# A change to a kernel

A Trainium2 kernel in Tile. Each change is traced through the code before it is run; then its result is given, and at the end why.

## The inputs

From the reference program:

~~~python
D_MODEL = 1024
BATCH = 1
SEQ = 512
DEPTH = 1
CONV_A_CH = 512
CONV_A_WIDTH = 31
CONV_A_LN_EPS = 1e-5
RWKV_HEADS = 8
RWKV_HEAD = 64
RWKV_DIM = RWKV_HEADS * RWKV_HEAD
LORA_W = 64
LORA_A = 64
LORA_G = 128
RWKV_GN_EPS = 64e-5
LRU_DIM = 1024
LRU_HEADS = 8
LRU_BLOCK = LRU_DIM // LRU_HEADS
LRU_CONV = 4
LRU_C = 8.0
N_EXPERTS = 64
TOP_K = 8
N_GROUPS = 8
TOPK_GROUPS = 4
EXPERT_FF = 256
SHARED_FF = 256
ROUTED_SCALE = 2.5
MOE_BLOCK = 128
NORM_EPS = 1e-6
N_BRANCH = 3
N_MOD = 6
COLS_A = 2 * CONV_A_CH
COLS_B = 3 * RWKV_DIM + LORA_W + LORA_A + LORA_G
COLS_C = 2 * LRU_DIM
COLS_G = N_BRANCH * D_MODEL
IN_COLS = COLS_A + COLS_B + COLS_C + COLS_G
MIX_SPLITS = (COLS_A, COLS_A + COLS_B, COLS_A + COLS_B + COLS_C)
RWKV_SPLITS = (RWKV_DIM, 2 * RWKV_DIM, 3 * RWKV_DIM, 3 * RWKV_DIM + LORA_W,
               3 * RWKV_DIM + LORA_W + LORA_A)
kernel_name = 'adaln_hybrid_conv_rwkv7_rglru_moe'
~~~

## The kernel

This version passes the check below. Parts that the changes do not touch are left out, as marked.

~~~python
import math
from contextlib import ExitStack
import concourse.bass as bass
import concourse.tile as tile
from concourse import mybir
from concourse.bass import ds
from concourse._compat import with_exitstack
F32 = mybir.dt.float32
F32R = mybir.dt.float32r
BF = mybir.dt.bfloat16
I32 = mybir.dt.int32
AF = mybir.ActivationFunctionType
OP = mybir.AluOpType
AX = mybir.AxisListType
PSUM = bass.MemoryType.PSUM
DRAM = bass.MemoryType.DRAM
IOA = bass.IndirectOffsetOnAxis
P = 128
D = 1024
S = 512
KT = D // P
TT = S // P
CH = 64
NCH = S // CH
E = 64
RW0, CV0, LR0, GT0 = 1024, 0, 2816, 4864
DEC = math.exp(-0.5)
NORM_EPS = 1e-6
@with_exitstack
def trunk(ctx, tc, x, c, ada_w, ada_b, norm1, norm2, w_in, conv_a_w, conv_a_b, ln_a_g, ln_a_b,
          proj_a, mu_b, w0, w_up, a0, a_up, g_up, k_k, k_a, r_k, gn_b_g, gn_b_b, proj_b,
          conv_c_w, conv_c_b, lru_wa, lru_ba, lru_wx, lru_bx, lru_lambda, proj_c, w_out,
          router_w, router_bias, exp_w1, exp_w3, exp_w2, sh_w1, sh_w3, sh_w2, final_norm, out,
          dbg=None):
    nc = tc.nc
    V, A, G, T = nc.vector, nc.scalar, nc.gpsimd, nc.tensor
    dbg = dbg or {}
    x, out = x[0], out[0]
    ada_w, w_in, proj_a, proj_b, proj_c, w_out = (a[0] for a in (ada_w, w_in, proj_a, proj_b, proj_c, w_out))
    keep = ctx.enter_context(tc.tile_pool(name="keep", bufs=1))
    dram = ctx.enter_context(tc.tile_pool(name="dram", bufs=1, space=DRAM))
    def split(hi, lo, src, lo_engine=None):
        A.activation(hi, src, AF.Copy)
        (lo_engine or V).tensor_tensor(lo, src, hi.bitcast(F32), op=OP.subtract)
    def mm3(ps, l, r, first, last):
        T.matmul(ps, l[0], r[0], start=first, stop=False)
        T.matmul(ps, l[1], r[0], start=False, stop=False)
        T.matmul(ps, l[0], r[1], start=False, stop=last)
    iota = keep.tile([P, P], F32, name="iota")
    G.iota(iota, pattern=[[1, P]], base=0, channel_multiplier=0, allow_small_or_imprecise_dtypes=True)
    iop = keep.tile([P, 1], F32, name="iop")
    G.iota(iop, pattern=[[0, 1]], base=0, channel_multiplier=1, allow_small_or_imprecise_dtypes=True)
    ident = keep.tile([P, P], F32, name="ident")
    V.tensor_scalar(ident, iota, iop, None, op0=OP.is_equal)
    ones = keep.tile([P, P], F32, name="ones")
    V.memset(ones, 1.0)
    mhalf = keep.tile([P, 1], F32, name="mhalf")
    V.memset(mhalf, -0.5)
    def rsq(t):
        G.tensor_tensor(t, t, mhalf.to_broadcast(list(t.shape)), op=OP.pow)
    def rsqw(t):
        A.activation(t, t, AF.Sqrt)
        V.reciprocal(t, t)
    modr = dram.tile([4, D], F32, name="modr")
    h2d = dram.tile([S + P, D], F32, name="h2d")
    acc = dram.tile([S + P, D], F32, name="acc")
    x1d = dram.tile([S, D], F32, name="x1d")
    table = dram.tile([P * 4 * E, 2], F32, name="table")
    mix = ctx.enter_context(ExitStack())
    wp = mix.enter_context(tc.tile_pool(name="wp", bufs=1))
    zst = ExitStack()
    psi_close = ExitStack()
    psi = psi_close.enter_context(tc.tile_pool(name="psi", bufs=1, space=PSUM))
    big = zst.enter_context(tc.tile_pool(name="big", bufs=1))
    par, off = big.tile([P, 3, P], F32, name="par"), {}
    hT = (big.tile([P, KT, S], F32R, name="hT_hi"), big.tile([P, KT, S], F32R, name="hT_lo"))
    plist = [("norm1", norm1, 8), ("ab", ada_b[:, :2 * D], 16), ("mu", mu_b, 14), ("w0", w0, 4), ("a0", a0, 4),
# ... lines 78 to 81 left out
    at, groups = 0, 0
    for name, ap, n in plist:
        if at % P + n > P:
            at = (at // P + 1) * P
        off[name] = at
        at += n
    assert at <= 3 * P
# ... lines 89 to 94 left out
    st0 = ExitStack()
    sp = st0.enter_context(tc.tile_pool(name="start", bufs=1))
    ps0 = st0.enter_context(tc.tile_pool(name="ps0", bufs=1, space=PSUM))
    cond = big.tile([P, KT], F32, name="cond")
    A.dma_start(cond, c.rearrange("o (p k) -> p (o k)", p=P))
    A.activation(cond, cond, AF.Silu)
# ... lines 101 to 132 left out
    for k in range(KT):
        pt = ps0.tile([P, S], F32, name="pt", bufs=2)
# ... lines 135 to 143 left out
    for k in range(KT):
        hf = sp.tile([P, S], F32, name="hf", bufs=2)
# ... lines 146 to 150 left out
    def load_w(parts):
        raw = wp.tile([P, KT, 256], F32, name="w_raw", bufs=2)
# ... lines 153 to 165 left out
        ps = psi.tile([P, S], F32, name=name, bufs=2 if name == "ps_in" else 1)
# ... lines 167 to 172 left out
    def pair(pool, n, name):
        return pool.tile([P, n, S], F32R, name=name + "_hi"), pool.tile([P, n, S], F32R, name=name + "_lo")
# ... lines 175 to 178 left out
    rp = rst.enter_context(tc.tile_pool(name="rp", bufs=1))
    lp = rst.enter_context(tc.tile_pool(name="lp", bufs=1))
# ... lines 181 to 186 left out
    V.tensor_tensor(srow, srow, iop, op=OP.add)
# ... lines 188 to 199 left out
        V.tensor_scalar(l2, li, m, None, op0=OP.logical_shift_right)
        V.tensor_scalar(s2, si, m, None, op0=OP.logical_shift_right)
        V.tensor_tensor(lev[:, m], l2, s2, op=OP.is_gt)
        V.tensor_scalar(l2, l2, 1, None, op0=OP.logical_shift_right)
        V.tensor_scalar(s2, s2, 1, None, op0=OP.logical_shift_right)
        V.tensor_tensor(la, l2, s2, op=OP.is_equal)
# ... lines 206 to 213 left out
    V.tensor_tensor(cmean, ident, bmean, op=OP.subtract)
# ... lines 215 to 219 left out
        A.activation(t, ps, AF.Copy, scale=omu[:, i:i + 1])
# ... lines 221 to 237 left out
    UC = 4
    US = UC * CH
# ... lines 240 to 254 left out
    def ps_bank(shape=(UC, P)):
# ... lines 256 to 258 left out
    def each(ps, l, r, start=True, stop=True):
        for i in range(UC):
            T.matmul(ps[:, i], l[:, i], r[:, i], start=start, stop=stop)
    def unit(c, hf):
        par = hf
        tq = slice(hf * US, hf * US + US)
        cq = slice(c * P, (c + 1) * P)
        k, r, v = kr["k", c][:, tq], kr["r", c][:, tq], kr["v", c][:, tq]
        ew = rp.tile([P, 9, US], F32, name="ew")
        sg, a, L, eL, eN, kk, kp, inv, sq = (ew[:, i] for i in range(9))
# ... lines 269 to 275 left out
        V.tensor_tensor(sg, L, sg, op=OP.subtract)
        A.activation(sq, k, AF.Square, scale=col("k_k", c))
        ps = ps_bank((US,))
        T.matmul(ps, bones, sq, start=True, stop=True)
        V.tensor_scalar(inv, ps, 1e-24, None, op0=OP.max)
        A.activation(inv, inv, AF.Ln)
        A.activation(inv, inv, AF.Exp, scale=-0.5)
        A.activation(eL, L, AF.Exp, scale=-DEC)
        A.activation(sg, sg, AF.Exp, scale=-DEC)
        A.activation(eN, L, AF.Exp, scale=DEC)
# ... lines 286 to 289 left out
        V.scalar_tensor_tensor(kp, kp, 1.0, k, op0=OP.add, op1=OP.mult)
        G.tensor_tensor(a, a, kk, op=OP.mult)
# ... lines 292 to 303 left out
        ps = ps_bank((UC, CH))
# ... lines 305 to 308 left out
        ps = ps_bank()
# ... lines 310 to 313 left out
        ps = ps_bank()
# ... lines 315 to 317 left out
        ps = ps_bank((UC, CH))
# ... lines 319 to 328 left out
        ps = ps_bank((UC, CH))
# ... lines 330 to 332 left out
        ps = ps_bank((US,))
        T.matmul(ps, bones, sq, start=True, stop=True)
        bon = rp.tile([P, US], F32, name="bon", bufs=2)
        V.tensor_tensor(bon, ps, v, op=OP.mult)
# ... lines 337 to 339 left out
        ps = ps_bank()
# ... lines 341 to 343 left out
        for m in range(1, 6):
# ... lines 345 to 348 left out
            Y = rp.tile([P, UC, P], F32, name="Y")
            py = ps_bank()
            each(py, Bm, Ti)
            A.activation(Y, py, AF.Copy)
            pt = ps_bank()
# ... lines 354 to 359 left out
        X, Y = rp.tile([P, UC, P], F32, name="X"), rp.tile([P, UC, P], F32, name="Y")
        ps = ps_bank()
        each(ps, Tt, rr)
        A.activation(X, ps, AF.Copy)
        ps = ps_bank()
        each(ps, Bm, X)
        V.tensor_copy(Y, ps)
        ps = ps_bank()
# ... lines 368 to 371 left out
        ps = ps_bank()
# ... lines 373 to 376 left out
        ps = ps_bank()
# ... lines 378 to 381 left out
        ps = ps_bank((UC, CH))
# ... lines 383 to 387 left out
        for i in range(UC):
# ... lines 389 to 392 left out
            else:
                py = ps_bank((CH,))
# ... lines 395 to 408 left out
        gn = rp.tile([P, 3, US], F32, name="gn")
        d, sq, vr = gn[:, 0], gn[:, 1], gn[:, 2]
        ps = ps_bank((US,))
        T.matmul(ps, cmean, y, start=True, stop=True)
        A.activation(d, ps, AF.Copy)
        A.activation(sq, ps, AF.Square)
        ps = ps_bank((US,))
        T.matmul(ps, bmean, sq, start=True, stop=True)
        A.activation(vr, ps, AF.Ln, bias=eps_gn)
        A.activation(vr, vr, AF.Exp, scale=-0.5)
        V.tensor_tensor(d, d, vr, op=OP.mult)
        G.tensor_scalar(d, d, col("gn_g", c), col("gn_b", c), op0=OP.mult, op1=OP.add)
        G.tensor_tensor(d, d, bon, op=OP.add)
        ps = ps_bank((US,))
        T.matmul(ps, lora[:, 1, cq], xg[:, tq], start=True, stop=True)
        V.tensor_tensor(d, d, ps, op=OP.mult)
# ... lines 425 to 429 left out
        for hf in range(2):
# ... lines 431 to 438 left out
        ps = psl.tile([1, 512], F32, name="ps_g", bufs=1)
        T.matmul(ps, ones[:, 0:1], ac, start=True, stop=True)
        V.tensor_tensor(br, ps, br, op=OP.add)
# ... lines 442 to 470 left out
        T.matmul(pvr, om, us, start=(ct == 0), stop=(ct == 3))
# ... lines 472 to 483 left out
    V.tensor_tensor(sc[1], lam, sc[0], op=OP.min)
    A.activation(sc[1], sc[1], AF.Exp)
    V.tensor_scalar(sc[2], sc[1], 1.0, None, op0=OP.add)
    V.tensor_scalar(sc[3], sc[2], -1.0, None, op0=OP.add)
    A.activation(sc[2], sc[2], AF.Ln)
    V.tensor_scalar(sc[4], sc[3], 0.0, None, op0=OP.is_equal)
    V.tensor_tensor(sc[5], sc[3], sc[4], op=OP.add)
    V.tensor_tensor(sc[2], sc[2], sc[4], op=OP.add)
    V.reciprocal(sc[5], sc[5])
    V.tensor_tensor(sc[2], sc[2], sc[5], op=OP.mult)
    V.tensor_tensor(sc[1], sc[1], sc[2], op=OP.mult)
    V.tensor_scalar(sc[0], sc[0], 0.0, None, op0=OP.max)
    V.tensor_tensor(sc[0], sc[0], sc[1], op=OP.add)
    c8 = lp.tile([P, 8], F32, name="c8")
    V.tensor_scalar(c8, sc[0], -8.0, None, op0=OP.mult)
    for j in range(4):
# ... lines 500 to 504 left out
        for h in range(2):
# ... lines 506 to 508 left out
            A.activation(xp[:, 3:], pcx[h], AF.Copy)
# ... lines 510 to 513 left out
            wl = lp.tile([P, 2, P], F32, name="wl", bufs=2)
            nc.sync.dma_start(wl[:, 0], lru_wa[0, i])
            nc.sync.dma_start(wl[:, 1], lru_wx[0, i])
            ga, gx = lp.tile([P, S], F32, name="ga", tag="w0"), lp.tile([P, S], F32, name="gx", tag="w1")
            for dst, z, b in ((ga, 0, "lba"), (gx, 1, "lbx")):
                ps = psl.tile([P, S], F32, name="ps_g", bufs=1)
                T.matmul(ps, wl[:, z], xc, start=True, stop=True)
                A.activation(dst, ps, AF.Sigmoid, bias=col(b, i))
# ... lines 522 to 526 left out
            A.activation(la_, ga, AF.Square)
            V.scalar_tensor_tensor(th, la_, 1.0, th, op0=OP.add, op1=OP.mult)
            A.activation(th, th, AF.Sqrt, scale=2.0 ** 100)
            V.scalar_tensor_tensor(xc, th, 2.0 ** -50, xc, op0=OP.mult, op1=OP.mult)
            hh = gx
            V.tensor_tensor_scan(hh, ga, xc, 0.0, op0=OP.mult, op1=OP.add)
# ... lines 533 to 546 stand in the diff
    for i in range(16):
        zr = mp.tile([P, S], F32, name="zr", bufs=2)
        nc.sync.dma_start(zr, zd[i])
# ... lines 550 to 556 stand in the diff
        sgs = {}
        for b in range(3):
            pgs = in_cols(GT0 + b * D + j * 256)
            for h in range(2):
                sgs[b, h] = mp.tile([P, S], F32, name=f"sgs{b}{h}")
                A.activation(sgs[b, h], pgs[h], AF.Sigmoid)
# ... lines 563 to 569 stand in the diff
                    mm3(ps, (w[h][0][:, k0 + k], w[h][1][:, k0 + k]), (zz[0][:, z0 + k], zz[1][:, z0 + k]), k == 0, k == n - 1)
                if b == 0:
                    V.tensor_tensor(m, ps, sgs[b, h], op=OP.mult)
# ... lines 573 to 734 stand in the diff
    def after_fill(read):
# ... lines 736 to 745 stand in the diff
    V.tensor_scalar(sv[:, 1], cnt, -256.0, 0.0, op0=OP.add, op1=OP.max)
    svf = sv.rearrange("p a e -> p (a e)")
    cls, cum = rt([3, P], "cls"), rt([2, P], "cum")
    V.tensor_scalar(cls[:, 0], svf, 128.5, None, op0=OP.is_gt)
    V.tensor_scalar(cls[:, 2], svf, 0.5, None, op0=OP.is_gt)
    V.tensor_scalar(cls[:, 1], svf, 64.5, None, op0=OP.is_lt)
# ... lines 752 to 754 left out
    nn_, mi = rt([5], "nn_"), rt([2], "mi", I32)
# ... lines 756 to 761 left out
    lf, cl_ = rt([2, P], "lf"), rt([2 * P], "cl_")
    for j in range(2):
        V.scalar_tensor_tensor(lf[:, j], cum[:, j], nn_[:, 3:4], cls[:, j], op0=OP.is_lt, op1=OP.mult)
# ... lines 765 to 768 left out
    V.tensor_tensor_scan(cl_, ones[:, 0:1].to_broadcast([P, 2 * P]), lf.rearrange("p a e -> p (a e)"), 0.0, op0=OP.mult, op1=OP.add)
    V.tensor_copy(nn_[:, 1:2], cl_[:, 2 * P - 1:])
    it, jk2, th = rt([4], "it"), rt([2 * P], "jk2"), rt([1], "th")
    V.scalar_tensor_tensor(jk2[:, :P], cum[:, 0], iop, ones, op0=OP.is_le, op1=OP.mult, accum_out=it[:, 0:1])
    V.scalar_tensor_tensor(jk2[:, :P], cum[:, 1], iop, ones, op0=OP.is_le, op1=OP.mult, accum_out=it[:, 1:2])
    one2 = ones[:, 0:1].to_broadcast([P, 2 * P])
    V.scalar_tensor_tensor(jk2, cl_, iop, one2, op0=OP.is_le, op1=OP.mult, accum_out=it[:, 2:3])
    V.tensor_tensor(th, iop, nn_[:, 2:3], op=OP.subtract)
    V.scalar_tensor_tensor(jk2, cl_, th, one2, op0=OP.is_le, op1=OP.mult, accum_out=it[:, 3:4])
# ... lines 778 to 784 stand in the diff
    v_, b_, r_, c_ = (lv[0:1, j] for j in range(4))
    V.tensor_scalar(v_, ips, 255.0, None, op0=OP.min)
    V.tensor_scalar(b_, v_, 127.5, None, op0=OP.is_gt)
    V.scalar_tensor_tensor(v_, b_, -128.0, v_, op0=OP.mult, op1=OP.add)
    V.tensor_scalar(r_, v_, 63.5, None, op0=OP.is_gt)
    V.scalar_tensor_tensor(v_, r_, -64.0, v_, op0=OP.mult, op1=OP.add)
    V.scalar_tensor_tensor(b_, r_, 2.0, b_, op0=OP.mult, op1=OP.add)
    V.scalar_tensor_tensor(c_, v_, 4.0, b_, op0=OP.mult, op1=OP.add)
    V.memset(items[:, 6], 0)
    iv = items[:, 0:6].rearrange("o (b a) e -> o a b e", a=2)
# ... lines 795 to 800 stand in the diff
        after_fill(nc.sync.dma_start(idc[z * CH:z * CH + CH].bitcast(F32).rearrange("p a x -> p (a x)"), tview[:CH]))
# ... lines 802 to 859 stand in the diff
    for t in xg + xc:
        V.memset(t, 0.0)
# ... lines 862 to 874 stand in the diff
        G.tensor_copy(ia[s], idxw[:, ds(cl, 2)])
        for b in range(n):
            G.indirect_dma_start(out=xg[b], out_offset=None, in_=h2d, in_offset=IOA(ap=ia[s][:, b, 0:1], axis=0),
                                 bounds_check=S - 1, oob_is_err=False)
    def gather_c(row, j):
        s = j % 2
        cl = G.value_load(items[0:1, row + 1, j:j + 1], min_val=0, max_val=4 * E - 1)
        G.tensor_copy(ic[s], idc[:, ds(cl, 1)].rearrange("p c x -> p (c x)"))
        G.indirect_dma_start(out=xc[s], out_offset=None, in_=h2c, in_offset=IOA(ap=ic[s][:, 0:1], axis=0),
                             bounds_check=2 * S - 1, oob_is_err=False)
    def slots(src, shape, name):
        t = ep.tile([P] + shape, I32, name=name, bufs=2)
# ... lines 887 to 921 stand in the diff
                q = slice(h * 512, h * 512 + 512)
                T.matmul(py, hT[0][:, k], wh[4 + k][:, q], start=(k == 0), stop=False)
                T.matmul(py, hT[0][:, k], wl[4 + k][:, q], start=False, stop=False)
                T.matmul(py, hT[1][:, k], wh[4 + k][:, q], start=False, stop=(k == 1))
            if h:
# ... lines 927 to 943 stand in the diff
                T.matmul(ph[z * CH:z * CH + CH, :256], l, rc[j % 2][:, k * 512 + z * 256:k * 512 + z * 256 + 256],
                         start=(k == 0), stop=(k == KT - 1))
        return ph
    def act_c(ph):
        hs, hw = ep.tile([P, 256], F32, name="hsc"), ep.tile([P, 256], F32, name="hwc")
        A.activation(hs[CH:], ph[:CH, :256], AF.Silu)
        V.tensor_tensor(hw[CH:], hs[CH:], ph[CH:, :256], op=OP.mult)
        return hw
    def turn_c(hw):
        p3 = pse.tile([P, 2, P], F32, name="p3")
        for k in range(2):
            T.transpose(p3[:, k, :CH], hw[CH:, k * P:(k + 1) * P], ident[CH:, CH:])
        hc = ep.tile([P, 2, CH], F32, name="hc")
        V.tensor_copy(hc, p3[:, :, :CH])
        return hc
    def down_c(j, sl, hc):
        py = pse.tile([P, 512], F32, name="py", bufs=2)
# ... lines 961 to 974 stand in the diff
        for u in range(4):
            up_a(ph, u)
# ... lines 977 to 1037 stand in the diff
    nc.sync.dma_start(fn, final_norm[None, :].to_broadcast([P, D]))
    gm2 = fp.tile([P, D], F32, name="gm2")
    nc.sync.dma_start(gm2, modr[3:4].to_broadcast([P, D]))
    fs = fp.tile([P, TT], F32, name="fs")
    for t in range(TT):
        xr = fp.tile([P, D], F32, name="xr", bufs=4)
        nc.scalar.dma_start(xr, x1d[t * P:(t + 1) * P])
        m = fp.tile([P, D], F32, name="fm", bufs=4)
        nc.sync.dma_start(m, acc[t * P:(t + 1) * P])
        V.tensor_tensor(m, m, gm2, op=OP.mult)
        V.tensor_tensor(m, m, xr, op=OP.add)
        A.activation(xr, m, AF.Square, accum_out=fs[:, t:t + 1])
        V.tensor_scalar(fs[:, t:t + 1], fs[:, t:t + 1], 1.0 / D, NORM_EPS, op0=OP.mult, op1=OP.add)
        rsq(fs[:, t:t + 1])
        V.scalar_tensor_tensor(m, m, fs[:, t:t + 1], fn, op0=OP.mult, op1=OP.mult)
        nc.sync.dma_start(out[t * P:(t + 1) * P], m)
_INS = ['x', 'c', 'ada_w', 'ada_b', 'norm1', 'norm2', 'w_in', 'conv_a_w', 'conv_a_b', 'ln_a_g', 'ln_a_b', 'proj_a',
        'mu_b', 'w0', 'w_up', 'a0', 'a_up', 'g_up', 'k_k', 'k_a', 'r_k', 'gn_b_g', 'gn_b_b', 'proj_b', 'conv_c_w',
        'conv_c_b', 'lru_wa', 'lru_ba', 'lru_wx', 'lru_bx', 'lru_lambda', 'proj_c', 'w_out', 'router_w',
        'router_bias', 'exp_w1', 'exp_w3', 'exp_w2', 'sh_w1', 'sh_w3', 'sh_w2', 'final_norm']
_OUTS = [((1, 512, 1024), 'float32')]
def kernel(**inputs):
# ... lines 1060 to 1066 left out
    for name in _INS:
        a = _np.ascontiguousarray(inputs[name])
        arrays[f"in_{name}_dram"] = a
        args.append(nc.dram_tensor(f"in_{name}_dram", a.shape, _mybir.dt.from_np(a.dtype), kind="ExternalInput").ap())
    for i, (shape, dtype) in enumerate(_OUTS):
# ... lines 1072 to 1077 left out
~~~

## The check

Each version is built for the chip and then run in the instruction-level simulator with its race detector on. The run must end, and the outputs must be finite and agree with the reference within bounds. A version can fail by a data race, a semaphore race, a deadlock, NaN or inf, wrong values, a read of memory that it has not written, or a refusal by the build. The simulator fills memory that was never written with NaN and refuses most reads of bytes that still belong to an earlier tile. Tile gives a tile its slot at its first write; tiles of one tag take their slots in the order in which the code first writes them, while other ready work may be reordered; a deadlock over slots is found when the kernel is built.

## Change 1, to the kernel above

~~~diff
--- before.py
+++ after.py
@@ -533,14 +533,6 @@
             V.tensor_tensor(hh, hh, yg[h], op=OP.mult)
             nc.sync.dma_start(zd[8 + i], hh)
     rst.close()
-    x1st = ExitStack()
-    xp1 = x1st.enter_context(tc.tile_pool(name="xp1", bufs=1, side="right"))
-    x1 = xp1.tile([P, TT, D], F32, name="x1")
-    bst = ExitStack()
-    bcp = bst.enter_context(tc.tile_pool(name="bcp", bufs=1, side="right"))
-    bc = bcp.tile([P, 3, D], F32, name="bcast")
-    for i in range(3):
-        nc.scalar.dma_start(bc[:, i], modr[i:i + 1].to_broadcast([P, D]))
     mst = ExitStack()
     mp = mst.enter_context(tc.tile_pool(name="mp", bufs=1))
     zz = pair(mp, 16, "z")
@@ -550,7 +542,7 @@
         split(zz[0][:, i], zz[1][:, i], zr)
     psm = mst.enter_context(tc.tile_pool(name="psm", bufs=1, space=PSUM))
     gst = ExitStack()
-    mg = gst.enter_context(tc.tile_pool(name="mgp", bufs=1, side="right")).tile([P, KT, S], F32, name="mg")
+    mT = pair(gst.enter_context(tc.tile_pool(name="mTp", bufs=1, side="right")), KT, "mT")
     pav, pbv, pcv = (a.rearrange("(k p) n -> p k n", p=P) for a in (proj_a, proj_b, proj_c))
     for j in range(4):
         q = slice(j * 256, j * 256 + 256)
@@ -563,7 +555,7 @@
         wab = load_w([pav[:, :, q], pbv[:, :, q]])
         wc = load_w([pcv[:, :, q]])
         for h in range(2):
-            m = mg[:, 2 * j + h]
+            m = mp.tile([P, S], F32, name="m", bufs=2)
             for b, (w, k0, n, z0) in enumerate(((wab, 0, 4, 0), (wab, 4, 4, 4), (wc, 0, 8, 8))):
                 ps = psm.tile([P, S], F32, name="ps_p", bufs=2)
                 for k in range(n):
@@ -573,162 +565,101 @@
                 else:
                     V.tensor_tensor(sgs[b, h], ps, sgs[b, h], op=OP.mult)
                     V.tensor_tensor(m, m, sgs[b, h], op=OP.add)
+            split(mT[0][:, 2 * j + h], mT[1][:, 2 * j + h], m)
     mst.close()
     psi_close.close()
     zst.close()
-    ost = ExitStack()
-    op_ = ost.enter_context(tc.tile_pool(name="op", bufs=1))
-    pso = ost.enter_context(tc.tile_pool(name="pso", bufs=1, space=PSUM))
-    mT = pair(op_, KT, "mT")
-    for k in range(KT):
-        split(mT[0][:, k], mT[1][:, k], mg[:, k])
-    for t in range(TT):
-        nc.sync.dma_start(x1[:, t], x[t * P:(t + 1) * P])
-    for j in range(2):
-        q = slice(j * 512, j * 512 + 512)
-        wo = (op_.tile([P, KT, 512], F32R, name="wo_hi", bufs=2), op_.tile([P, KT, 512], F32R, name="wo_lo", bufs=2))
-        for k in range(KT):
-            wr = op_.tile([P, 512], F32, name="wr", bufs=4)
-            nc.sync.dma_start(wr, w_out[k * P:(k + 1) * P, q])
-            split(wo[0][:, k], wo[1][:, k], wr)
-        for t in range(TT):
-            ps = pso.tile([P, 512], F32, name="ps_o", bufs=4)
-            for k in range(KT):
-                l = (mT[0][:, k, t * P:(t + 1) * P], mT[1][:, k, t * P:(t + 1) * P])
-                mm3(ps, l, (wo[0][:, k], wo[1][:, k]), k == 0, k == KT - 1)
-            tm = op_.tile([P, 512], F32, name="tm", bufs=2)
-            V.tensor_tensor(tm, ps, bc[:, 0, q], op=OP.mult)
-            V.tensor_tensor(x1[:, t, q], x1[:, t, q], tm, op=OP.add)
-    ost.close()
-    gst.close()
     mix.close()
-    if "x1" in dbg:
-        nc.sync.dma_start(dbg["x1"].rearrange("(t p) d -> p t d", p=P), x1)
-    T4, NL = TT, 96
+    NL = 96
     kp = ctx.enter_context(tc.tile_pool(name="kp", bufs=1))
+    h2T = [kp.tile([P, TT, KT, P], F32R, name=n) for n in ("h2T_hi", "h2T_lo")]
+    row, ti = kp.tile([P, TT, 8, 2], F32, name="row"), kp.tile([P, TT, 8], I32, name="ti")
     hst = ExitStack()
     hp = hst.enter_context(tc.tile_pool(name="hp", bufs=1))
     psh = hst.enter_context(tc.tile_pool(name="psh", bufs=1, space=PSUM))
-    zero = hp.tile([P, D], F32, name="zero")
-    V.memset(zero, 0.0)
-    nc.sync.dma_start(acc[S:], zero)
-    nc.sync.dma_start(h2d[S:], zero)
+    ost = ExitStack()
+    op_ = ost.enter_context(tc.tile_pool(name="op", bufs=1, side="right"))
+    pso = ost.enter_context(tc.tile_pool(name="pso", bufs=1, space=PSUM, side="right"))
+    wo = pair(op_, 2 * KT, "wo")
+    for j in range(2):
+        for k in range(KT):
+            wr = op_.tile([P, 512], F32, name="wr", bufs=4)
+            nc.sync.dma_start(wr, w_out[k * P:(k + 1) * P, j * 512:j * 512 + 512])
+            split(wo[0][:, j * KT + k], wo[1][:, j * KT + k], wr)
+    g1, sh2, sc2, n2 = (hp.tile([P, D], F32, name=n) for n in ("g1", "sh2", "sc2", "n2"))
+    for i, t in enumerate((g1, sh2, sc2)):
+        nc.scalar.dma_start(t, modr[i:i + 1].to_broadcast([P, D]))
+    nc.scalar.dma_start(n2, norm2.to_broadcast([P, D]))
+    V.scalar_tensor_tensor(sc2, sc2, 1.0, n2, op0=OP.add, op1=OP.mult)
+    rw = hp.tile([P, KT, E], F32, name="rw")
+    nc.scalar.dma_start(rw, router_w[0].rearrange("(k p) e -> p k e", p=P))
+    rbias = hp.tile([P, E], F32, name="rbias")
+    nc.scalar.dma_start(rbias, router_bias.to_broadcast([P, E]))
+    V.memset(n2, 0.0)
+    nc.scalar.dma_start(acc[S:], n2)
     tb = hp.tile([P, 4 * E, 2], F32, name="tb")
-    V.memset(tb, 0.0)
-    V.tensor_scalar(tb[:, :, 0].bitcast(I32), iop.to_broadcast([P, 4 * E]), float(S), None, op0=OP.add)
-    nc.sync.dma_start(table.rearrange("(p c) x -> p (c x)", p=P), tb.rearrange("p c x -> p (c x)"))
-    rw = hp.tile([P, KT, E], F32, name="rw")
-    nc.sync.dma_start(rw, router_w[0].rearrange("(k p) e -> p k e", p=P))
-    rbias = hp.tile([P, E], F32, name="rbias")
-    nc.sync.dma_start(rbias, router_bias.to_broadcast([P, E]))
-    n2 = hp.tile([P, D], F32, name="n2row")
-    nc.sync.dma_start(n2, norm2.to_broadcast([P, D]))
-    V.scalar_tensor_tensor(bc[:, 2], bc[:, 2], 1.0, n2, op0=OP.add, op1=OP.mult)
-    ss2 = hp.tile([P, TT], F32, name="ss2")
-    h2 = hp.tile([P, TT, D], F32, name="h2")
-    h2T = (hp.tile([P, KT, S], F32R, name="h2T_hi"), hp.tile([P, KT, S], F32R, name="h2T_lo"))
-    plg = psh.tile([P, TT, E], F32, name="plg")
-    for t in range(TT):
-        A.activation(h2[:, t], x1[:, t], AF.Square, accum_out=ss2[:, t:t + 1])
-        V.tensor_scalar(ss2[:, t:t + 1], ss2[:, t:t + 1], 1.0 / D, NORM_EPS, op0=OP.mult, op1=OP.add)
-        rsq(ss2[:, t:t + 1])
-        V.scalar_tensor_tensor(h2[:, t], x1[:, t], ss2[:, t:t + 1], bc[:, 2], op0=OP.mult, op1=OP.mult)
-        V.tensor_tensor(h2[:, t], h2[:, t], bc[:, 1], op=OP.add)
-        nc.sync.dma_start(h2d[t * P:(t + 1) * P], h2[:, t])
-        nc.sync.dma_start(x1d[t * P:(t + 1) * P], x1[:, t])
-        tq = slice(t * P, t * P + P)
-        for g2 in range(2):
-            ps = psh.tile([P, 4, P], F32, name="ps_t", bufs=2)
-            ks = slice(g2 * 4, g2 * 4 + 4)
-            for i in range(4):
-                T.transpose(ps[:, i], h2[:, t, (g2 * 4 + i) * P:(g2 * 4 + i + 1) * P], ident)
-            hf = hp.tile([P, 4, P], F32, name="hf2", bufs=4)
-            V.tensor_copy(hf, ps)
-            split(h2T[0][:, ks, tq], h2T[1][:, ks, tq], hf)
-            for i in range(4):
-                k = g2 * 4 + i
-                T.matmul(plg[:, t], hf[:, i], rw[:, k], start=(k == 0), stop=(k == KT - 1))
-    if "h2" in dbg:
-        nc.sync.dma_start(dbg["h2"].rearrange("(t p) d -> p t d", p=P), h2)
-    def rt(shape, name, dt=F32):
-        return hp.tile([P] + shape, dt, name=name)
-    s = rt([T4, E], "score")
-    A.activation(s, plg, AF.Sigmoid)
-    bi = rt([T4, 8, 8], "biased")
-    V.tensor_tensor(bi.rearrange("p t g e -> p t (g e)"), s, rbias[:, None, :].to_broadcast([P, T4, E]), op=OP.add)
-    top = rt([T4 * 8, 8], "gtop")
-    big_ = bi.rearrange("p t g e -> p (t g) e")
-    for g in range(T4 * 8):
-        V.max(top[:, g], big_[:, g])
-    gs = rt([T4, 8], "gs")
-    V.tensor_tensor(gs.rearrange("p t g -> p (t g)"), top[:, :, 0], top[:, :, 1], op=OP.add)
-    gt, eq, low = rt([T4, 8, 8], "gt"), rt([T4, 8, 8], "eq"), rt([8, 8], "low")
+    G.memset(tb, 0.0)
+    G.tensor_scalar(tb[:, :, 0].bitcast(I32), iop.to_broadcast([P, 4 * E]), float(S), None, op0=OP.add)
+    nc.scalar.dma_start(table.rearrange("(p c) x -> p (c x)", p=P), tb.rearrange("p c x -> p (c x)"))
+    def rt(shape, name, dt=F32, bufs=1):
+        return hp.tile([P] + shape, dt, name=name, bufs=bufs)
     it8 = iota[:, :8]
+    low, ecol = rt([8, 8], "low"), rt([E], "ecol")
     V.tensor_tensor(low, it8[:, None, :].to_broadcast([P, 8, 8]), it8[:, :, None].to_broadcast([P, 8, 8]), op=OP.is_lt)
-    for t in range(T4):
-        other = gs[:, t, None, :].to_broadcast([P, 8, 8])
-        own = gs[:, t, :, None].to_broadcast([P, 8, 8])
-        V.tensor_tensor(gt[:, t], other, own, op=OP.is_gt)
-        V.tensor_tensor(eq[:, t], other, own, op=OP.is_equal)
-        V.tensor_tensor(eq[:, t], eq[:, t], low, op=OP.mult)
-    V.tensor_tensor(gt, gt, eq, op=OP.add)
-    rk, gm, gn = rt([T4, 8], "rk"), rt([T4, 8], "gm"), rt([T4, 8], "gn")
-    V.tensor_reduce(rk, gt, axis=AX.X, op=OP.add)
-    V.tensor_scalar(gm, rk, 3.5, None, op0=OP.is_lt)
-    V.tensor_scalar(gn, gm, 1e30, -1e30, op0=OP.mult, op1=OP.add)
-    mk, rep, t8, M = rt([T4, 8, 8], "mk"), rt([T4, E], "rep"), rt([T4, 8], "t8"), rt([T4, E], "M")
-    for t in range(T4):
-        V.tensor_tensor(mk[:, t], bi[:, t], gm[:, t, :, None].to_broadcast([P, 8, 8]), op=OP.mult)
-        V.tensor_tensor(mk[:, t], mk[:, t], gn[:, t, :, None].to_broadcast([P, 8, 8]), op=OP.add)
-    mkf = mk.rearrange("p t g e -> p t (g e)")
-    for t in range(T4):
-        V.max(t8[:, t], mkf[:, t])
-        V.match_replace(out=rep[:, t], in_to_replace=t8[:, t], in_values=mkf[:, t], imm_value=-3e38)
-    V.tensor_scalar(M, rep, -3e38, None, op0=OP.is_equal)
-    Mb = rt([T4, E], "Mb", BF)
-    V.tensor_copy(Mb, M)
-    sel, sm, rs_, W = rt([T4, E], "sel"), rt([T4], "sm"), rt([T4], "rs_"), rt([T4, E], "W")
-    V.tensor_tensor(sel, s, M, op=OP.mult)
-    V.tensor_reduce(sm, sel, axis=AX.X, op=OP.add)
-    V.reciprocal(rs_, sm)
-    for t in range(T4):
-        V.tensor_scalar(W[:, t], sel[:, t], rs_[:, t:t + 1], 2.5, op0=OP.mult, op1=OP.mult)
+    V.tensor_scalar(ecol, iota[:, :E], 4.0, 1.0, op0=OP.mult, op1=OP.add)
     before, ones_b = rt([P], "before", BF), rt([P], "ones_b", BF)
     V.tensor_scalar(before, iota, iop, None, op0=OP.is_gt)
     V.memset(ones_b, 1.0)
-    pps = psh.tile([P, T4, E], F32, name="pos_ps")
-    for t in range(T4):
+    Mb = rt([TT, E], "Mb", BF)
+    filled = []
+    def route(t, plg):
+        s = rt([E], "score", bufs=2)
+        A.activation(s, plg, AF.Sigmoid)
+        bi, top, gs = rt([8, 8], "biased"), rt([8, 8], "gtop"), rt([8], "gs")
+        V.tensor_tensor(bi.rearrange("p g e -> p (g e)"), s, rbias, op=OP.add)
+        for g in range(8):
+            V.max(top[:, g], bi[:, g])
+        V.tensor_tensor(gs, top[:, :, 0], top[:, :, 1], op=OP.add)
+        gt, eq, rk, gm = rt([8, 8], "gt"), rt([8, 8], "eq"), rt([8], "rk"), rt([8], "gm")
+        other, own = gs[:, None, :].to_broadcast([P, 8, 8]), gs[:, :, None].to_broadcast([P, 8, 8])
+        V.tensor_tensor(gt, other, own, op=OP.is_gt)
+        V.tensor_tensor(eq, other, own, op=OP.is_equal)
+        V.tensor_tensor(eq, eq, low, op=OP.mult)
+        V.tensor_tensor(gt, gt, eq, op=OP.add)
+        V.tensor_reduce(rk, gt, axis=AX.X, op=OP.add)
+        V.tensor_scalar(gm, rk, 3.5, -1e30, op0=OP.is_gt, op1=OP.mult)
+        V.tensor_tensor(bi, bi, gm[:, :, None].to_broadcast([P, 8, 8]), op=OP.add)
+        bf = bi.rearrange("p g e -> p (g e)")
+        t8, rep, M = rt([8], "t8"), rt([E], "rep"), rt([E], "M")
+        V.max(t8, bf)
+        V.match_replace(out=rep, in_to_replace=t8, in_values=bf, imm_value=-3e38)
+        V.tensor_scalar(M, rep, -3e38, None, op0=OP.is_equal)
+        V.tensor_copy(Mb[:, t], M)
+        pos = psh.tile([P, E], F32, name="ps_m")
         for v in range(t):
-            T.matmul(pps[:, t], ones_b, Mb[:, v], start=(v == 0), stop=False)
-        T.matmul(pps[:, t], before, Mb[:, t], start=(t == 0), stop=True)
-    cps = psh.tile([P, E], F32, name="cnt_ps")
-    for t in range(T4):
-        T.matmul(cps, ones_b, Mb[:, t], start=(t == 0), stop=(t == T4 - 1))
-    pos, blk, key, ecol = rt([T4, E], "pos"), rt([T4, E], "blk"), rt([T4, E], "key"), rt([E], "ecol")
-    V.tensor_copy(pos, pps)
-    V.tensor_scalar(ecol, iota[:, :E], 4.0, 1.0, op0=OP.mult, op1=OP.add)
-    V.tensor_scalar(blk, pos, 127.5, None, op0=OP.is_gt)
-    for v in (255.5, 383.5):
-        V.scalar_tensor_tensor(blk, pos, v, blk, op0=OP.is_gt, op1=OP.add)
-    V.scalar_tensor_tensor(key, pos, 256.0, ecol[:, None, :].to_broadcast([P, T4, E]), op0=OP.mult, op1=OP.add)
-    V.scalar_tensor_tensor(key, blk, -32767.0, key, op0=OP.mult, op1=OP.add)
-    V.tensor_tensor(key, key, M, op=OP.mult)
-    V.tensor_scalar(key, key, -1.0, None, op0=OP.add)
-    d8, ti = rt([T4, 8], "d8"), rt([T4, 8], "ti", I32)
-    row, jk = rt([T4, 8, 2], "row"), rt([E], "jk")
-    for t in range(T4):
-        V.max(d8[:, t], key[:, t])
-        V.tensor_copy(ti[:, t], d8[:, t])
+            T.matmul(pos, ones_b, Mb[:, v], start=(v == 0), stop=False)
+        T.matmul(pos, before, Mb[:, t], start=(t == 0), stop=True)
+        sel, sm, W = rt([E], "sel"), rt([1], "sm"), rt([E], "W")
+        V.scalar_tensor_tensor(sel, s, 1.0, M, op0=OP.mult, op1=OP.mult, accum_out=sm)
+        V.reciprocal(sm, sm)
+        V.tensor_scalar(W, sel, sm, 2.5, op0=OP.mult, op1=OP.mult)
+        blk, key, d8, jk = rt([E], "blk"), rt([E], "key"), rt([8], "d8"), rt([E], "jk")
+        V.tensor_scalar(blk, pos, 127.5, None, op0=OP.is_gt)
+        for v in (255.5, 383.5):
+            V.scalar_tensor_tensor(blk, pos, v, blk, op0=OP.is_gt, op1=OP.add)
+        V.scalar_tensor_tensor(key, pos, 256.0, ecol, op0=OP.mult, op1=OP.add)
+        V.scalar_tensor_tensor(key, blk, -32767.0, key, op0=OP.mult, op1=OP.add)
+        V.tensor_tensor(key, key, M, op=OP.mult)
+        V.max(d8, key)
+        V.tensor_scalar(ti[:, t], d8, -1.0, None, op0=OP.add)
         V.tensor_scalar(row[:, t, :, 0].bitcast(I32), iop.to_broadcast([P, 8]), 128.0 * t, None, op0=OP.add)
         for j in range(8):
-            V.scalar_tensor_tensor(jk, key[:, t], d8[:, t, j:j + 1], W[:, t], op0=OP.is_equal, op1=OP.mult,
+            V.scalar_tensor_tensor(jk, key, d8[:, j:j + 1], W, op0=OP.is_equal, op1=OP.mult,
                                    accum_out=row[:, t, j, 1:2])
-    filled = []
-    for t in range(T4):
         for j in range(8):
             st = G.indirect_dma_start(out=table, out_offset=IOA(ap=ti[:, t, j:j + 1], axis=0), in_=row[:, t, j],
                                       in_offset=None)
-            if t + j:
+            if filled:
                 tc.declare_no_dep(st.ins, group="table", reason="rows of the table are distinct")
             tc.add_to_no_dep_group("table", st.ins)
             filled.append(st.ins)
@@ -736,10 +667,55 @@
         for w in filled:
             tc.add_manual_dep(read.ins, w.name, mybir.DependencyInfo(mybir.DependencyClass.Sync, mybir.DependencyReason.DATA),
                               reason="the whole table is read")
-    idxw = kp.tile([P, 4 * E + 1, 2], I32, name="idxw")
-    V.memset(idxw[:, 4 * E], S)
-    after_fill(nc.sync.dma_start(idxw[:, :4 * E].bitcast(F32).rearrange("p a x -> p (a x)"),
-                                 table.rearrange("(p c) x -> p (c x)", p=P)))
+    ss2 = hp.tile([P, TT], F32, name="ss2")
+    for t in range(TT):
+        tq = slice(t * P, t * P + P)
+        x1 = hp.tile([P, D], F32, name="x1", bufs=2)
+        nc.sync.dma_start(x1, x[tq])
+        for j in range(2):
+            q = slice(j * 512, j * 512 + 512)
+            ps = pso.tile([P, 512], F32, name="ps_o", bufs=4)
+            for k in range(KT):
+                mm3(ps, (mT[0][:, k, tq], mT[1][:, k, tq]), (wo[0][:, j * KT + k], wo[1][:, j * KT + k]), k == 0, k == KT - 1)
+            tm = hp.tile([P, 512], F32, name="tm", bufs=2)
+            V.tensor_tensor(tm, ps, g1[:, q], op=OP.mult)
+            V.tensor_tensor(x1[:, q], x1[:, q], tm, op=OP.add)
+        nc.sync.dma_start(x1d[tq], x1)
+        if "x1" in dbg:
+            nc.sync.dma_start(dbg["x1"][tq], x1)
+        h2 = hp.tile([P, D], F32, name="h2", bufs=2)
+        A.activation(h2, x1, AF.Square, accum_out=ss2[:, t:t + 1])
+        V.tensor_scalar(ss2[:, t:t + 1], ss2[:, t:t + 1], 1.0 / D, NORM_EPS, op0=OP.mult, op1=OP.add)
+        rsq(ss2[:, t:t + 1])
+        V.scalar_tensor_tensor(h2, x1, ss2[:, t:t + 1], sc2, op0=OP.mult, op1=OP.mult)
+        V.tensor_tensor(h2, h2, sh2, op=OP.add)
+        nc.sync.dma_start(h2d[tq], h2)
+        if "h2" in dbg:
+            nc.sync.dma_start(dbg["h2"][tq], h2)
+        plg = psh.tile([P, E], F32, name="plg")
+        for g2 in range(2):
+            ps = psh.tile([P, 4, P], F32, name="ps_t", bufs=2)
+            ks = slice(g2 * 4, g2 * 4 + 4)
+            for i in range(4):
+                T.transpose(ps[:, i], h2[:, (g2 * 4 + i) * P:(g2 * 4 + i + 1) * P], ident)
+            hf = hp.tile([P, 4, P], F32, name="hf2", bufs=2)
+            A.activation(hf, ps, AF.Copy)
+            split(h2T[0][:, t, ks], h2T[1][:, t, ks], hf)
+            for i in range(4):
+                k = g2 * 4 + i
+                T.matmul(plg, hf[:, i], rw[:, k], start=(k == 0), stop=(k == KT - 1))
+        route(t, plg)
+    ost.close()
+    gst.close()
+    est = ExitStack()
+    ew = est.enter_context(tc.tile_pool(name="ew", bufs=1, side="right"))
+    pse = est.enter_context(tc.tile_pool(name="pse", bufs=1, space=PSUM, side="right"))
+    wh = [ew.tile([P, 1024], F32R, name=f"wh{u}") for u in range(6)]
+    wl = [ew.tile([P, 1024], F32R, name=f"wl{u}") for u in range(6)]
+    ra, rad = [ew.tile([P, 4096], F32, name=f"ra{s}") for s in range(2)], ew.tile([P, 2048], F32, name="rad")
+    cps = psh.tile([P, E], F32, name="ps_m")
+    for t in range(TT):
+        T.matmul(cps, ones_b, Mb[:, t], start=(t == 0), stop=(t == TT - 1))
     cnt, sv = rt([E], "cnt"), rt([2, E], "sv")
     V.tensor_copy(cnt, cps)
     V.tensor_scalar(sv[:, 0], cnt, 256.0, None, op0=OP.min)
@@ -778,7 +754,7 @@
     V.tensor_scalar(th, th, -0.5, None, op0=OP.is_gt)
     V.tensor_tensor(it[:, 3:4], it[:, 3:4], it[:, 0:1], op=OP.subtract)
     V.scalar_tensor_tensor(it[:, 0:1], it[:, 3:4], th, it[:, 0:1], op0=OP.mult, op1=OP.add)
-    ips = psh.tile([1, 3, P], F32, name="it_ps")
+    ips = psh.tile([1, 3, P], F32, name="it_ps", tag="ps_m")
     for j in range(3):
         T.matmul(ips[:, j], it[:, j:j + 1], ident, start=True, stop=True)
     items, lv = kp.tile([1, 7, P], I32, name="items"), rt([4, 3, P], "lv")
@@ -795,6 +771,10 @@
     V.tensor_copy(iv[:, 0], v_)
     V.tensor_copy(iv[:, 1], c_)
     V.tensor_copy(items[:, 6, 0:2], nn_[0:1, 0:2])
+    idxw = kp.tile([P, 4 * E + 1, 2], I32, name="idxw")
+    V.memset(idxw[:, 4 * E], S)
+    after_fill(nc.sync.dma_start(idxw[:, :4 * E].bitcast(F32).rearrange("p a x -> p (a x)"),
+                                 table.rearrange("(p c) x -> p (c x)", p=P)))
     idc = kp.tile([P, 4 * E, 2], I32, name="idc")
     tview = table.rearrange("(p c) x -> p (c x)", p=P)
     for z in range(2):
@@ -802,58 +782,13 @@
     up = rt([1], "up")
     V.tensor_scalar(up, iop, 63.5, None, op0=OP.is_gt)
     V.tensor_scalar(idc[:, :, 0], idc[:, :, 0], 2.0, up, op0=OP.mult, op1=OP.add)
-    swh, sw2h = hp.tile([P, KT, 512], F32R, name="swh"), hp.tile([P, 2, D], F32R, name="sw2h")
-    swl, sw2l = hp.tile([P, KT, 512], F32R, name="swl"), hp.tile([P, 2, D], F32R, name="sw2l")
-    s1v, s3v = (a[0].rearrange("(k p) f -> p k f", p=P) for a in (sh_w1, sh_w3))
-    for i in range(4):
-        ks = slice(2 * i, 2 * i + 2)
-        sw = hp.tile([P, 2, 512], F32, name="sw", bufs=2)
-        nc.sync.dma_start(sw[:, :, :256], s1v[:, ks])
-        nc.sync.dma_start(sw[:, :, 256:], s3v[:, ks])
-        split(swh[:, ks], swl[:, ks], sw)
-    s2v = sh_w2[0].rearrange("(k p) f -> p k f", p=P)
-    for i in range(2):
-        sw = hp.tile([P, 2, 512], F32, name="sw", bufs=2).rearrange("p a b -> p (a b)")
-        nc.sync.dma_start(sw, s2v[:, i])
-        split(sw2h[:, i], sw2l[:, i], sw)
-    for t in range(TT):
-        tq = slice(t * P, t * P + P)
-        ps = psh.tile([P, 512], F32, name="ps_s")
-        for k in range(KT):
-            mm3(ps, (h2T[0][:, k, tq], h2T[1][:, k, tq]), (swh[:, k], swl[:, k]), k == 0, k == KT - 1)
-        hs = hp.tile([P, 256], F32, name="hs", bufs=2)
-        A.activation(hs, ps[:, :256], AF.Silu)
-        V.tensor_tensor(hs, hs, ps[:, 256:], op=OP.mult)
-        pt = psh.tile([P, 2, P], F32, name="ps_t", bufs=2)
-        for k in range(2):
-            T.transpose(pt[:, k], hs[:, k * P:(k + 1) * P], ident)
-        hh, hl = hp.tile([P, 2, P], F32R, name="hsh", bufs=2), hp.tile([P, 2, P], F32R, name="hsl", bufs=2)
-        split(hh, hl, pt)
-        ysh = hp.tile([P, D], F32, name="ysh", bufs=2)
-        for j in range(2):
-            q = slice(j * 512, j * 512 + 512)
-            ps = psh.tile([P, 512], F32, name="ps_s")
-            for k in range(2):
-                mm3(ps, (hh[:, k], hl[:, k]), (sw2h[:, k, q], sw2l[:, k, q]), k == 0, k == 1)
-            if j:
-                A.activation(ysh[:, q], ps, AF.Copy)
-            else:
-                V.tensor_copy(ysh[:, q], ps)
-        nc.sync.dma_start(acc[tq], ysh)
     hst.close()
-    bst.close()
-    x1st.close()
-    est = ExitStack()
-    ep = est.enter_context(tc.tile_pool(name="ep", bufs=1))
-    pse = est.enter_context(tc.tile_pool(name="pse", bufs=1, space=PSUM))
     n_four = nc.values_load(items[0:1, 6, 0:1], min_val=0, max_val=15)
     n_left = nc.values_load(items[0:1, 6, 1:2], min_val=0, max_val=NL)
-    ra, rc = ([ep.tile([P, 6144], F32, name=f"{n}{s}") for s in range(2)] for n in ("ra", "rc"))
-    wh = [ep.tile([P, 1024], F32R, name=f"wh{u}") for u in range(6)]
-    wl = [ep.tile([P, 1024], F32R, name=f"wl{u}") for u in range(6)]
+    ep = est.enter_context(tc.tile_pool(name="ep", bufs=1))
+    psx = est.enter_context(tc.tile_pool(name="psx", bufs=1, space=PSUM))
+    rc, rcd = [ep.tile([P, 4096], F32, name=f"rc{s}") for s in range(2)], ep.tile([P, 2048], F32, name="rcd")
     xg = [ep.tile([P, D], F32, name=f"xg{b}") for b in range(2)]
-    xh = [ep.tile([P, KT, P], F32R, name=f"xh{b}") for b in range(2)]
-    xl = [ep.tile([P, KT, P], F32R, name=f"xl{b}") for b in range(2)]
     ia = [ep.tile([P, 2, 2], I32, name=f"ia{s}") for s in range(2)]
     ic = [ep.tile([P, 2], I32, name=f"ic{s}") for s in range(2)]
     xc = [ep.tile([P, 512], F32, name=f"xc{s}") for s in range(2)]
@@ -862,13 +797,14 @@
     w1v, w3v, w2v = (a[0].rearrange("e (k p) f -> p e k f", p=P) for a in (exp_w1, exp_w3, exp_w2))
     h2c, accc = (t.rearrange("t (a d) -> (t a) d", a=2) for t in (h2d, acc))
     GA, GC, GL = 0, 2, 4
-    def load(raw, row, j):
+    def load_up(raw, row, j):
         e = nc.sync.value_load(items[0:1, row, j:j + 1], min_val=0, max_val=E - 1)
-        up = raw[j % 2][:, :4096].rearrange("p (k f) -> p k f", k=KT)
+        up = raw[j % 2].rearrange("p (k f) -> p k f", k=KT)
         nc.sync.dma_start(up[:, :, :256], w1v[:, ds(e, 1)].rearrange("p e k f -> p (e k) f"))
         nc.sync.dma_start(up[:, :, 256:], w3v[:, ds(e, 1)].rearrange("p e k f -> p (e k) f"))
-        nc.sync.dma_start(raw[j % 2][:, 4096:].rearrange("p (k f) -> p k f", k=2),
-                          w2v[:, ds(e, 1)].rearrange("p e k f -> p (e k) f"))
+    def load_down(raw, row, j):
+        e = nc.sync.value_load(items[0:1, row, j:j + 1], min_val=0, max_val=E - 1)
+        nc.sync.dma_start(raw.rearrange("p (k f) -> p k f", k=2), w2v[:, ds(e, 1)].rearrange("p e k f -> p (e k) f"))
     def gather_a(row, j, n=2):
         s = j % 2
         cl = G.value_load(items[0:1, row + 1, j:j + 1], min_val=0, max_val=4 * E - 1)
@@ -887,35 +823,35 @@
         G.tensor_copy(t, src)
         return t
     def split_a(j, u):
-        split(wh[u], wl[u], ra[j % 2][:, u * 1024:(u + 1) * 1024])
+        split(wh[u], wl[u], ra[j % 2][:, u * 1024:(u + 1) * 1024] if u < 4 else rad[:, (u - 4) * 1024:(u - 3) * 1024])
     def x_a(b, g):
-        pt = pse.tile([P, 4, P], F32, name="pt", bufs=2)
+        pt = psx.tile([P, 4, P], F32, name="pt", bufs=2)
         for k in range(4):
             T.transpose(pt[:, k], xg[b][:, (g * 4 + k) * P:(g * 4 + k + 1) * P], ident)
-        split(xh[b][:, g * 4:g * 4 + 4], xl[b][:, g * 4:g * 4 + 4], pt)
+        split(h2T[0][:, b, g * 4:g * 4 + 4], h2T[1][:, b, g * 4:g * 4 + 4], pt)
     def up_a(ph, u):
         for k in (2 * u, 2 * u + 1):
             q = slice(k % 2 * 512, k % 2 * 512 + 512)
             for b in ph:
-                T.matmul(ph[b], xh[b][:, k], wh[u][:, q], start=(k == 0), stop=False)
-                T.matmul(ph[b], xh[b][:, k], wl[u][:, q], start=False, stop=False)
-                T.matmul(ph[b], xl[b][:, k], wh[u][:, q], start=False, stop=(k == KT - 1))
+                T.matmul(ph[b], h2T[0][:, b, k], wh[u][:, q], start=(k == 0), stop=False)
+                T.matmul(ph[b], h2T[0][:, b, k], wl[u][:, q], start=False, stop=False)
+                T.matmul(ph[b], h2T[1][:, b, k], wh[u][:, q], start=False, stop=(k == KT - 1))
     def ps_up(bs):
-        return {b: pse.tile([P, 512], F32, name="ph", bufs=3) for b in bs}
-    def act_a(sl, b, ph):
-        hs, hw = ep.tile([P, 256], F32, name="hs", bufs=2), ep.tile([P, 256], F32, name="hw", bufs=2)
-        A.activation(hs, ph[b][:, :256], AF.Silu)
-        V.scalar_tensor_tensor(hw, hs, sl[:, b, 1:2].bitcast(F32), ph[b][:, 256:], op0=OP.mult, op1=OP.mult)
+        return {b: pse.tile([P, 512], F32, name="ph", bufs=2) for b in bs}
+    def act_a(ph, w=None):
+        hs, hw = ew.tile([P, 256], F32, name="hs", bufs=2), ew.tile([P, 256], F32, name="hw", bufs=2)
+        A.activation(hs, ph[:, :256], AF.Silu)
+        V.scalar_tensor_tensor(hw, hs, 1.0 if w is None else w.bitcast(F32), ph[:, 256:], op0=OP.mult, op1=OP.mult)
         return hw
     def turn_a(hw):
         p3 = pse.tile([P, 2, P], F32, name="p3")
         for k in range(2):
             T.transpose(p3[:, k], hw[:, k * P:(k + 1) * P], ident)
-        hh, hl = ep.tile([P, 2, P], F32R, name="hh", bufs=2), ep.tile([P, 2, P], F32R, name="hl", bufs=2)
+        hh, hl = ew.tile([P, 2, P], F32R, name="hh", bufs=2), ew.tile([P, 2, P], F32R, name="hl", bufs=2)
         split(hh, hl, p3)
         return hh, hl
-    def down_a(sl, b, hT):
-        y = ep.tile([P, D], F32, name="y", bufs=2)
+    def down_a(hT):
+        y = ew.tile([P, D], F32, name="y", bufs=2)
         for h in range(2):
             py = pse.tile([P, 512], F32, name="py", bufs=2)
             for k in range(2):
@@ -927,17 +863,19 @@
                 V.tensor_copy(y[:, 512:], py)
             else:
                 A.activation(y[:, :512], py, AF.Copy)
-        G.indirect_dma_start(out=acc, out_offset=IOA(ap=sl[:, b, 0:1], axis=0), in_=y, in_offset=None,
+        return y
+    def add_a(y, at):
+        G.indirect_dma_start(out=acc, out_offset=IOA(ap=at, axis=0), in_=y, in_offset=None,
                              compute_op=OP.add, bounds_check=S + P - 1, oob_is_err=True)
     def x_c(j):
-        pt = pse.tile([P, 4, P], F32, name="pt", bufs=2)
+        pt = psx.tile([P, 4, P], F32, name="pt", bufs=2)
         for k in range(4):
             T.transpose(pt[:, k], xc[j % 2][:, k * P:(k + 1) * P], ident)
         xt_ = ep.tile([P, 4, P], F32, name="xct")
         A.activation(xt_, pt, AF.Copy)
         return xt_
     def up_c(j, xt_):
-        ph = pse.tile([P, 512], F32, name="ph", bufs=3)
+        ph = psx.tile([P, 512], F32, name="phc")
         for k in range(KT):
             l = xt_[:, k % 4, k // 4 * CH:k // 4 * CH + CH]
             for z in range(2):
@@ -961,14 +899,14 @@
         for k in range(2):
             for z in range(2):
                 q = 4096 + k * 1024 + z * 512
-                T.matmul(py[z * CH:z * CH + CH], hc[:, k], rc[j % 2][:, q:q + 512], start=(k == 0), stop=(k == 1))
+                T.matmul(py[z * CH:z * CH + CH], hc[:, k], rcd[:, q - 4096:q - 3584], start=(k == 0), stop=(k == 1))
         y = ep.tile([P, 512], F32, name="yc", bufs=2)
         A.activation(y, py, AF.Copy, scale=sl[:, 1:2].bitcast(F32))
         G.indirect_dma_start(out=accc, out_offset=IOA(ap=sl[:, 0:1], axis=0), in_=y, in_offset=None,
                              compute_op=OP.add, bounds_check=2 * (S + P) - 1, oob_is_err=True)
-    def half(j):
-        load(ra, GA, j + 2)
-        load(rc, GC, j + 1)
+    def pair_of_runs(j):
+        load_up(ra, GA, j + 2)
+        load_up(rc, GC, j + 1)
         sa, sc_ = slots(ia[j % 2], [2, 2], "sa"), slots(ic[j % 2], [2], "sc_")
         xt_ = x_c(j)
         ph = ps_up((0, 1))
@@ -977,61 +915,87 @@
             if u < 3:
                 split_a(j + 1, u)
         phc = up_c(j, xt_)
-        hw = [act_a(sa, b, ph) for b in range(2)]
+        hw = [act_a(ph[b], sa[:, b, 1:2]) for b in range(2)]
         split_a(j + 1, 3)
         hT = [turn_a(hw[b]) for b in range(2)]
         hwc = act_c(phc)
         x_a(0, 0)
         hc = turn_c(hwc)
-        down_a(sa, 0, hT[0])
+        add_a(down_a(hT[0]), sa[:, 0, 0:1])
         x_a(0, 1)
-        down_a(sa, 1, hT[1])
+        add_a(down_a(hT[1]), sa[:, 1, 0:1])
         x_a(1, 0)
         x_a(1, 1)
         gather_a(GA, j + 2)
         gather_c(GC, j + 2)
         split_a(j + 1, 4)
         split_a(j + 1, 5)
+        load_down(rad, GA, j + 2)
         down_c(j, sc_, hc)
-    def rest(i):
-        load(ra, GL, i + 2)
+        load_down(rcd, GC, j + 1)
+    def block(i):
+        load_up(ra, GL, i + 2)
         sa = slots(ia[i % 2], [2, 2], "sa")
         ph = ps_up((0,))
         for u in range(4):
             up_a(ph, u)
             if u < 3:
                 split_a(i + 1, u)
-        hw = act_a(sa, 0, ph)
+        hw = act_a(ph[0], sa[:, 0, 1:2])
         split_a(i + 1, 3)
         x_a(0, 0)
         hT = turn_a(hw)
         x_a(0, 1)
         gather_a(GL, i + 2, 1)
-        down_a(sa, 0, hT)
+        add_a(down_a(hT), sa[:, 0, 0:1])
         split_a(i + 1, 4)
         split_a(i + 1, 5)
+        load_down(rad, GL, i + 2)
     with tc.manual_schedule():
+        up = ra[1].rearrange("p (k f) -> p k f", k=KT)
+        nc.sync.dma_start(up[:, :, :256], sh_w1[0].rearrange("(k p) f -> p k f", p=P))
+        nc.sync.dma_start(up[:, :, 256:], sh_w3[0].rearrange("(k p) f -> p k f", p=P))
+        nc.sync.dma_start(rad.rearrange("p (k f) -> p k f", k=2), sh_w2[0].rearrange("(k p) f -> p k f", p=P))
+        for u in range(6):
+            split_a(1, u)
+        load_up(ra, GA, 0)
+        load_down(rad, GA, 0)
+        load_up(rc, GC, 0)
+        load_down(rcd, GC, 0)
         gather_a(GA, 0)
         gather_c(GC, 0)
-        load(ra, GA, 0)
-        load(rc, GC, 0)
-        load(ra, GA, 1)
-        for b in range(2):
-            for g in range(2):
-                x_a(b, g)
+        for t in (0, 2):
+            ph = ps_up((t, t + 1))
+            for u in range(4):
+                up_a(ph, u)
+                if t:
+                    split_a(0, u)
+            hw = [act_a(ph[t]), act_a(ph[t + 1])]
+            if t:
+                x_a(0, 0)
+                x_a(0, 1)
+            else:
+                load_up(ra, GA, 1)
+            hT = [turn_a(hw[b]) for b in range(2)]
+            if t:
+                x_a(1, 0)
+                x_a(1, 1)
+            for b in range(2):
+                nc.sync.dma_start(acc[(t + b) * P:(t + b + 1) * P], down_a(hT[b]))
         gather_a(GA, 1)
         gather_c(GC, 1)
-        for u in range(6):
-            split_a(0, u)
+        split_a(0, 4)
+        split_a(0, 5)
+        load_down(rad, GA, 1)
         with ExitStack() as nest:
             for i in range(15):
                 nest.enter_context(tc.If(n_four > i))
-                half(2 * i)
-                half(2 * i + 1)
+                pair_of_runs(2 * i)
+                pair_of_runs(2 * i + 1)
         with ExitStack() as nest:
             for i in range(NL):
                 nest.enter_context(tc.If(n_left > i))
-                rest(i)
+                block(i)
     est.close()
     fp = ctx.enter_context(tc.tile_pool(name="fp", bufs=1))
     fn = fp.tile([P, D], F32, name="fn")
~~~

### Trace

**Step 1. The diff in order.**
- Hunk 1 drops the right-side pools `xp1` (16 KiB) and `bcp` (12 KiB) with the modr loads.
- Hunks 2-3 replace `mg` by the pair `mT` (32 KiB, right); `m` becomes an `mp` tile with 2 slots, and `split` fills `mT[..][:, 2*j+h]`.
- Hunk 4 rebuilds the output projection, norm and routing per token block. `h2T`, `row`, `ti` go to `kp`; `op` and `pso` go right; `ew` and `pse` open right before `hst.close()`; `ps_m` is shared by `pos`, `cps`, `ips`.
- Hunks 5-6 put `it_ps` on tag `ps_m` and move the `idxw` read later.
- Hunk 7 drops the separate shared expert; `ep` and `psx` open left after `hst.close()`.
- Later hunks split `load` into `load_up` and `load_down`, reuse `h2T` blocks 0 and 1 as the transposed-x buffers, give `rad` and `rcd` one slot each, and run the shared expert inside `manual_schedule`.

**Step 2. mT.** For j=0, h=0 the product sums land in `m`, then `split(mT[0][:, 0], mT[1][:, 0], m)`; j=3, h=1 fills index 7. All 8 indices are written before `mm3` reads `mT[0][:, k, tq]`. Right-side growth is 32 KiB against 16+16+12 removed. `mTp` opens first and `op_` opens above it; `ost.close()` precedes `gst.close()`. The order is proper.

**Step 3. wo and the modulation rows.** `wo` has 16 groups of 512: j=0 writes 0..7, j=1 writes 8..15, read as `j * KT + k`. `g1, sh2, sc2` receive modr rows 0, 1, 2, matching the old `bc[:, 0..2]`. `n2` is read by the `sc2` multiply, then cleared and stored to `acc[S:]`; those are tracked accesses of one tile. The removed `h2d[S:]` store: does anything read those rows? `gather_a` has `bounds_check=S - 1, oob_is_err=False`, and `gather_c` has `2*S - 1`, so rows from 512 on are skipped; `xg` and `xc` are cleared by `V.memset(t, 0.0)`.

**Step 4. Routing arithmetic.** For a masked group `gm = (rk > 3.5) * -1e30`, added to `bi`; a kept group adds 0. The largest eight therefore come from kept groups. `d8` is the maximum of `key` before subtracting 1, then `ti = d8 - 1`. Previously `key` itself had 1 subtracted and `d8` matched it; here `is_equal` compares un-subtracted values on both sides. Values stay below 2^24. `pos` at t=0 has one matmul with start and stop; at t=3, three `ones_b` matmuls then `before`. The weights `W = sel * (1/sm) * 2.5` agree with the old formula. `plg` is in its own bank, so its accumulation over k is not disturbed by the `ps_t` transposes between its matmuls.

**Step 5. Table scatter.** At t=0, j=0, `filled` is empty, so the ordinary dependency on the table's clearing DMA stays; later ones declare no dependency within the group. `after_fill` adds all 32 scatters to both kinds of table read. The `idxw` read only moved. Each block writes its own slice of `row` and `ti`.

**Step 6. Prologue of the expert loop.** `ra[1]` and `rad` take the shared weights; `split_a(1, u)` for u=0..5 fills `wh/wl`. `load_up(ra, GA, 0)` writes `ra[0]`; `load_down(rad, GA, 0)` follows the splits of u=4,5. At t=0, `up_a` uses blocks 0,1 of `h2T`. At t=2 it uses blocks 2,3, and `split_a(0, u)` overwrites `wh[u]` for u=0..3 after its use. `x_a(0, ..)` overwrites block 0 after its last reader at t=0. `down_a` uses `wh[4], wh[5]` before `split_a(0, 4)`. All four acc blocks are stored before accumulating.

**Step 7. Loop trips.** For j=0: `load_up(ra, GA, 2)` goes to `ra[0]`, already split; `split_a(1, 4)` reads `rad` loaded for run 1; then `load_down(rad, GA, 2)`. `rcd` holds run 0 until `down_c(0)`, then run 1. The last trip j=29 has the same order, as does `block(i)`. `q - 4096 : q - 3584` spans 512 columns within 0..2047. No stale operand appears.

**Step 8. SBUF in bytes around the projection.** `kp`: 32768+256+128+3584+2056+2048 = 40840. `hp` visible tiles: rows 16384, `rw`, `rbias`, `tb` 4352, masks and `Mb` 1536, score 512, route tiles about 3008, `ss2` 32, `x1/tm/h2/hf2` 24576, tail tiles including `lv` 6144 about 12704; sum about 63104. Right: 32768+65536+8192 = 106496. placeholder This is tight but not decided. `ew`: 49152+32768+8192+2048+2048+4096+8192 = 106496, the same.

**Step 9. PSUM banks.** The PSUM page gives 8 banks per partition, and PSUM tiles are padded to one bank. `psh`: `plg` 1, `ps_t` 2, `ps_m` 1, which is 4. `pso`: `ps_o` 4. Together 8, which fits. Next, `ost.close()` frees 4, then `pse = est.enter_context(tc.tile_pool(name="pse", ..., side="right"))` opens while `psh` is still open, because `hst.close()` comes far later and `cps` and `ips` are still taken from `psh`. How large is `pse`? `ph` with `bufs=2` is 2, `p3` 1, `py` with `bufs=2` is 2: 5 banks. `psh` 4 + `pse` 5 = 9 against 8.

Could `pse` take its space only when `ph` is first written, after `psh` closes? In the unchanged code `kp` opens beneath `hp` and still receives `idxw` and `items` after `hp` tiles exist, so a pool's extent appears to be counted whole from open to close rather than grown per call. On that reading the two pools overlap by one bank. After `hst.close()`, `psx` (`pt` 2, `phc` 1) with `pse` gives 8, which fits. The Trainium skill does not say when a pool's range is reserved, so some doubt remains.

**Step 10. Weighing.** Dataflow in steps 2 to 7 shows no fault. The riskiest item is the lifetime overlap of `psh` and `pse`: nine banks asked of eight, met at build before anything runs, with the near-full SBUF of step 8 as a second space risk. The forecast is a refusal by the build for lack of space; should pools reserve only at first write, the version would likely pass.

Verdict before the run: the build refuses it (chance of passing: 42 in 100).

### Result

The version was refused by the build.

~~~text
ValueError: Not enough space for pool "pse" with 10 kb per partition, max_allocated=0 in MemoryType.PSUM. There was 4 banks left
  Pool allocated at kernel.py:712
  line 1039, in kernel: trunk(tc, *args)
~~~

## Trying a fix

Step 9 found this fault. The message's "10 kb per partition" is the five banks of `pse`; "4 banks left" is what the open `psh` leaves. Moving `p3` to `psx`, which opens after `hst.close()`, supplies the missing bank and keeps every slot count.

~~~diff
--- before.py
+++ after.py
@@ -845,5 +845,5 @@
         return hw
     def turn_a(hw):
-        p3 = pse.tile([P, 2, P], F32, name="p3")
+        p3 = psx.tile([P, 2, P], F32, name="p3")
         for k in range(2):
             T.transpose(p3[:, k], hw[:, k * P:(k + 1) * P], ident)
@@ -889,5 +889,5 @@
         return hw
     def turn_c(hw):
-        p3 = pse.tile([P, 2, P], F32, name="p3")
+        p3 = psx.tile([P, 2, P], F32, name="p3")
         for k in range(2):
             T.transpose(p3[:, k, :CH], hw[CH:, k * P:(k + 1) * P], ident[CH:, CH:])
~~~

`pse` falls to `ph` 2 and `py` 2, so it fits beside the four banks of `psh`. Later `psx` holds `pt` 2, `phc` 1 and `p3` 1, which with `pse` makes eight. Both turns run only after `psx` opens. No slot is lost, so no new wait cycle arises. The remaining risk is SBUF: step 8 leaves under 1 KiB, and the refusal may have hidden a later fault. Chance of passing: 77 in 100.

The patched version passed the check.

The run confirms that the banks fit and that no second fault that the check can find stood behind the refusal; SBUF is accepted too, and the patched version was not run on a chip. The patch cures the fault for the check. It keeps the early opening of `pse` and every `bufs`; only the first use of `p3` is now tied to the space that `psh` leaves. Opening `pse` after `hst.close()` would fit by the same count, but no run tested it.

## Why change 1 failed

The rule is the build's, shown by the message, with the PSUM page giving 8 banks per partition: pools open at the same time must fit in them together, even where one pool's tiles are first written after the other closes. In the kernel before the change, `pse` was opened after `hst.close()`, so it never overlapped `psh`.

On a chip. The build refuses this version, so no program exists and nothing reaches a chip.

The trace in hindsight. Step 9 decided it, with its count of `psh` and `pse` together. Some of step 1's hunk labels are off: the `split` into `mT` stands in hunk 4, the per-block projection loop and the opening of `ew` and `pse` in hunk 5, the `ps_m` tag of `it_ps` in hunk 6, the moved `idxw` read in hunks 5 and 7, and the dropped shared expert with the opening of `ep` and `psx` in hunk 8.

Step 9 inferred from `kp` that a pool is counted whole from open to close and left that open. The result bears it out: the build refused `pse` beside the open `psh`, although `ph`, `p3` and `py` are first written only after `hst.close()`.

Step 8 called SBUF tight. The patch changes no SBUF tile and the patched version passed, so the space was enough. The dataflow closings of steps 2 to 7 could not be tested by the refused version; the patch leaves their lines alone, and the patched version's pass bears them out for the checked inputs.

To carry over. When a change opens a PSUM pool before an older one closes, add the banks of all pools open together, each tag's size in whole banks times its `bufs`, and compare with 8, even where the new pool's tiles are first written after the old pool closes.
